# A change to a kernel

A Trainium2 kernel in raw Bass. Each change is traced through the code before it is run; then its result is given, and at the end why.

## The inputs

From the reference program:

~~~python
D_MODEL = 1024
BATCH = 1
SEQ = 512
DEPTH = 1
DEC_BATCH = 8
DEC_SEQ = 1
PAST_LEN = 256
PAGE_SIZE = 128
N_META = 16
MIX_WIDTH = D_MODEL
H_M = 4
D_V_M = MIX_WIDTH // 2 // H_M
D_QK_M = D_V_M // 2
H_DA = 4
D_V_DA = MIX_WIDTH // 2 // H_DA
D_QK_DA = D_V_DA // 2
CHUNK = 128
Q_BLOCK = 128
N_GROUPS = 4
EXPERTS_PER_GROUP = 8
N_EXPERTS = N_GROUPS * EXPERTS_PER_GROUP
TOP_K_IN_GROUP = 2
D_EXPERT = D_MODEL // 4
EPS = 1e-6
FORGET_BIAS = 3.0
PROJ_SIZES = (H_M * D_QK_M, H_M * D_QK_M, H_M * D_V_M, H_M * D_V_M, H_M, H_M,
              H_DA * 2 * D_QK_DA, H_DA * 2 * D_QK_DA, H_DA * D_V_DA)
PROJ_WIDTH = sum(PROJ_SIZES)
kernel_name = 'hymba_mlstm_diffattn_hmoe_step'
~~~

The reference program's inputs, by name, type and shape:

~~~text
x_prompt: float32 [1, 512, 1024]
x_sample: float32 [8, 1, 1024]
cache_k: float32 [1, 20, 128, 4, 128]
cache_v: float32 [1, 20, 128, 4, 128]
state_C: float32 [1, 8, 4, 128, 64]
state_n: float32 [1, 8, 4, 64]
state_m: float32 [1, 8, 4]
page_table: int32 [8, 2]
meta_tokens: float32 [16, 1024]
norm_mix: float32 [1, 1024]
w_in: float32 [1, 1024, 3080]
b_gates: float32 [1, 8]
head_norm_m: float32 [1, 128]
lambda_q1: float32 [1, 64]
lambda_k1: float32 [1, 64]
lambda_q2: float32 [1, 64]
lambda_k2: float32 [1, 64]
head_norm_da: float32 [1, 128]
w_out: float32 [1, 1024, 1024]
norm_ffn: float32 [1, 1024]
w_group: float32 [1, 1024, 4]
b_group: float32 [1, 4]
w_router: float32 [1, 1024, 32]
b_router: float32 [1, 32]
w_gate_e: float32 [1, 32, 1024, 256]
w_up_e: float32 [1, 32, 1024, 256]
w_down_e: float32 [1, 32, 256, 1024]
norm_final: float32 [1024]
~~~

## The kernel

This version passes the check below. Parts that the changes do not touch are left out, as marked.

~~~python
import math
from contextlib import ExitStack
import concourse.bass as bass
from concourse import mybir
D = 1024
SEQ = 512
NMETA = 16
NDEC = 8
PAST = 256
PAGE = 128
NPAGES = PAST // PAGE
NPOOL = 20
H = 4
DQ = 64
DV = 128
NEXP = 32
NGRP = 4
EPG = NEXP // NGRP
DE = 256
KC = D // 128
FC = DE // 128
EPS = 1e-6
LAM_INIT = 0.8 - 0.6 * math.exp(-0.3 * 0)
NT = SEQ // 128
T4 = NT
S0 = 32
N4 = S0 + NDEC
TOK = SEQ + N4
NTILES = NT + 1
SLOTS = 64
PAIRS = NEXP // 2
ASSIGN = 2 * (SEQ + NMETA + NDEC)
XBLOCKS = (ASSIGN - 1) // SLOTS
XPAIRS = (XBLOCKS + 1) // 2 + 1
XBLOCKS = 2 * XPAIRS
XROW = NEXP * SLOTS
DUMP = XROW + XBLOCKS * SLOTS
GROWS = DUMP + 256
SECOND = 1024
assert TOK <= SECOND
NPAIRS = GROWS // 128
NOROW = 1 << 20
NOROOM = 4096
MAXQ = (SEQ + NMETA + NDEC) // SLOTS
STATIC = PAIRS + 1
LASTLY = (T4, 0, 1, 2, 3)
NSETS = 3
EARLY = NSETS
FULL = 10
TURNS = [(n, n) for n in range(FULL + 1)] + [(FULL, PAIRS)] + [(n, n) for n in range(FULL + 1, PAIRS)]
STATIC = len(TURNS)
LAST = {n: i for i, (n, c) in enumerate(TURNS)}
W_COLS = dict(mqk=0, mv=512, mo=1024, gates=1536, dq=1544, dk=2056, dv=2568)
BLOCKS = ["dv", "dq", "dk", "mqk", "mv", "mo", "wo0", "wo1"]
PROJ = BLOCKS[:6]
FEATURE = ("dq", "dk", "mqk")
UNITS = [(j, h) for j in (4, 0, 1, 2, 3) for h in range(H)]
def nrows(j):
    return 128 if j < NT else N4
def col(j):
    return 128 * j
def schedule():
    order = [("xt", 0), ("xt", 1)]
    for m in range(NT):
        order += [("acc", "dv", m)] + ([("xt", m + 2)] if m + 2 < NTILES else [])
    order += [("small", "dv")]
    def block(b):
        items = [("acc", b, m) for m in range(4)] + [("small", b)]
        if b != "dv" and b != "mo":
            items += [("ft", b)]
        if b == "dk":
            items += [("tok", "dk", j) for j in range(NT)]
        if b == "mqk":
            items += [("tok", "mk", j) for j in range(NT)]
        return items
    dk = block("dk")
    order += block("dq") + [("gates",)]
    for m in range(4):
        order += [dk[m], ("decscore", 2 * m), ("decscore", 2 * m + 1)] + ([("rowexp",)] if m == 1 else [])
    order += dk[4:] + [("rows",)]
    mqk, mv, mo = block("mqk"), block("mv"), block("mo")
    back = [("rct",)] + mqk[:1] + [("decsm",)] + mqk[1:] + [("dect",)] + mv[:1] + [("decmix",)] + mv[1:3] + [("decmix2",)]
    back += mv[3:4] + [("decsel",)] + mv[4:] + mo[:2]
    halves = lambda items: [part for i in items for part in ([("pre",) + i[1:], i] if i[0] == "acc" else [i])]
    back = halves(back)
    work = {"pre": 4, "acc": 4, "small": 4, "decmix": 3, "decmix2": 3}
    done, selected = 0, False
    total = sum(work.get(i[0], 1) for i in back)
    whole, normed, prev = [], None, None
    for n, u in enumerate(UNITS):
        if prev:
            order.append(("tp",) + prev)
        order.append(("qk",) + u)
        if normed is not None:
            order.append(("ona", normed))
        while back and (n == len(UNITS) - 1 or done + work.get(back[0][0], 1) / 2 < total * (n + 1) / len(UNITS)):
            done += work.get(back[0][0], 1)
            selected |= back[0][0] == "decsel"
            order.append(back.pop(0))
        if normed is not None:
            order.append(("oa", normed))
            normed = None
        if prev:
            order.append(("pv",) + prev)
            whole += [prev[0]] if prev[1] == H - 1 else []
        if selected and whole and n < len(UNITS) - 1:
            normed = whole.pop(0)
            order.append(("hsa", normed))
        prev = u
    inner = tuple(i[1] for i in order if i[0] == "hsa")
    outer = [j for j in range(NTILES) if j not in inner]
    fill = iter(halves(mo[2:4]) + mo[4:] + [("wa", j, half) for j in range(NT) for half in range(2)] + [("wa", T4, 0)])
    more = lambda: [next(fill)]
    sig = iter([("sig", j, half) for j in range(NTILES) for half in range(2)])
    gate = lambda: [next(sig)]
    norm = lambda kind: [(kind, j) for j in outer]
    order += [("decay", 0)] + more() + [("tp",) + prev, ("mqk_s", 0)] + more() + [("pv",) + prev] + norm("hsa")
    order += [("decay", 1), ("mpa", 0)] + gate() + more() + [("mqk_s", 1)] + norm("ona") + more() + [("mpb", 0), ("decay", 2)]
    order += norm("oa") + gate() + more() + [("mpa", 1)] + gate() + more() + [("mqk_s", 2)] + gate() + more()
    order += [("mpb", 1), ("decay", 3), ("mdec1",)] + more() + [("mpa", 2)] + gate() + more() + [("mqk_s", 3), ("wsk",)] + more()
    order += [("mpb", 2)] + gate() + more() + [("mpa", 3)] + gate() + more() + [("mdec2",), ("mpb", 3)] + more()
    order += [("hs", 0), ("hs", 1)] + gate() + [("on", 0)] + gate() + [("hs", 2), ("on", 1), ("cfin",)] + more()
    order += gate() + [("ot", 0)]
    assert not list(fill) and not list(sig)
    for j in range(NTILES):
        order += [(k, j + d) for k, d in (("hs", 3), ("on", 2), ("ot", 1)) if j + d < NTILES]
        norm = [("rt", j - 1), ("xn", j - 1)] if j else []
        order += norm + [("wo", j, 0)] if j == T4 else [("wo", j, 0)] + norm
        order += [("wo", j, 1)] if j < T4 else []
        order += [("logit", j - 1)] if j else []
        order += [("mdec3",)] if j == 2 else []
    order += [("rt", T4), ("xn", T4), ("logit", T4), ("rank",), ("invert",), ("order",), ("weights",)]
    return order
ORDER = schedule()
def small_bank(b):
    return "a0" if b == "mo" else "t"
def last_half(item):
    return item[0] == "wo" and (item[2] == 1 or item[1] == T4)
def banks_of(item):
    kind = item[0]
    if kind == "xt":
        return ("Sa",) if item[1] % 2 == 0 else ("Sb",)
    if kind == "acc":
        return ("a%d" % (item[2] % 2),)
    if kind in ("wo", "wa"):
        return ("a%d" % item[2],)
    if kind == "small":
        return (small_bank(item[1]),)
    if kind == "tp":
        return ("t", "m") if item[1] < NT else ("m",)
    if kind == "tok":
        return ("pt"[item[2] % 2],)
    if kind == "rt":
        return ("Sb" if item[1] < T4 else "Sa",)
    return {"ot": ("Sa",), "gates": ("t", "p"), "ft": ("p",),
            "rct": ("t",), "decsm": ("t",), "dect": ("p",), "decmix": ("t",), "decmix2": ("p",), "decsel": ("t",), "qk": ("Sa", "Sb"), "pv": ("p",),
            "mqk_s": ("Sa", "Sb"), "mpa": ("t",), "mpb": ("p",), "oa": ("t",), "mdec2": ("t",), "cfin": ("t",),
            "logit": ("t",), "rank": ("p",), "invert": ("t",)}.get(kind, ())
def fillings():
    count, nth = {}, {}
    for item in ORDER:
        for b in banks_of(item):
            region = b.rstrip("2")
            nth[item, b] = count.get(region, 0)
            count[region] = count.get(region, 0) + 1
    return nth, count
NTH, TOTAL = fillings()
NCONST = 15
NFIN = 5
def counted(match, base=0):
    return {item: base + n + 1 for n, item in enumerate(i for i in ORDER if match(i))}
RSQ = counted(lambda i: i[0] in ("hsa", "hs") or last_half(i), NTILES)
SUMS = counted(lambda i: i[0] in ("hsa", "hs"))
NORMED = counted(lambda i: i[0] in ("ona", "on"))
INNER = [i for i in ORDER[:ORDER.index(("decay", 0))] if i[0] == "hsa"]
OFF = [0, 512, 896, 1152]
def build(nc, x_prompt, x_sample, cache_k, cache_v, state_C, state_n, state_m, page_table, meta_tokens,
# ... lines 178 to 182 left out
    ALU, ACT, AX = mybir.AluOpType, mybir.ActivationFunctionType, mybir.AxisListType
    ctx = ExitStack()
    with ctx:
        def sb(name, shape, dt=f32):
            return ctx.enter_context(nc.sbuf_tensor(name, shape, dt))
        def sem(name):
            return ctx.enter_context(nc.semaphore(name))
        def dram(name, shape):
            return nc.dram_tensor(name, shape, f32, kind="Internal").ap()
# ... lines 192 to 199 left out
        XHT = sb("XHT", [128, 2 * NTILES * D + KC * TOK])
        X = XHT[:, 0:NTILES * D].rearrange("p (j d) -> p j d", d=D)
        HO = XHT[:, NTILES * D:2 * NTILES * D].rearrange("p (j d) -> p j d", d=D)
        hT = XHT[:, 2 * NTILES * D:].rearrange("p (k t) -> p k t", t=TOK)
        WS = sb("WS", [128, 18432])
        FT = sb("FT", [128, 12 * TOK])
        DVt = sb("DVt", [128, NTILES, H * DV])
        MVA = sb("MVA", [128, NTILES, H, DV + 1])
        MO = sb("MO", [128, NTILES, H * DV])
        MK = sb("MK", [128, NTILES, H * DQ])
# ... lines 210 to 222 left out
        RC = sb("RC", [128, NTILES, 68])
# ... lines 224 to 252 left out
        mqkT = FT[:, 8 * TOK:12 * TOK].rearrange("p (m t) -> p m t", t=TOK)
        feat = {"dq": dqT, "dk": dkT, "mqk": mqkT}
        hn = [HO[:, 0, :], HO[:, 1, :]]
        tokst = [HO[:, n // 2, 512 * (n % 2):512 * (n % 2) + 512] for n in range(6)]
        blkslot = [WS[:, 4096 * s:4096 * (s + 1)].rearrange("p (k n) -> p k n", n=512) for s in range(3)]
        SC = WS[:, 12288:18432]
        GB = SC[:, 0:H * TOK].rearrange("p (h t) -> p h t", t=TOK)
        WTs = [(SC[:, o:o + 1280], SC[0:NMETA, o + 1280:o + 1280 + TOK]) for o in (2208, 4040)]
        P2 = [SC[:, o:o + 2 * 528].rearrange("p (m s) -> p m s", m=2) for o in (2208, 4040)]
        AT = SC[:, 5096:5096 + 640].rearrange("p (b t) -> p b t", t=128)
        R = SC[:, 4040:4040 + TOK]
# ... lines 264 to 273 left out
        qring = [MVA[:, n, :, :].rearrange("p h d -> p (h d)")[:, 0:512] for n in range(NTILES)] + [kring[4]]
        vring = kring[:4] + [HO[:, n, 0:512] for n in range(4)]
        C0 = WS[:, 8192:8192 + 2048].rearrange("p (b d) -> p b d", d=DQ)
        QB = WS[:, 10240:10240 + 2048].rearrange("p (b d) -> p b d", d=DQ)
        dvflat = DVt[:, :, :].rearrange("p a b -> p (a b)")
        sqd, junk2 = dvflat[:, 0:D], dvflat[:, D:2 * D]
        bank = [ctx.enter_context(nc.psum_tensor("bank%d" % n, [128, 512], f32)) for n in (0, 1)]
        Sps = ctx.enter_context(nc.psum_tensor("scores", [128, 2, 1024], f32))
        pt_, pp_ = (ctx.enter_context(nc.psum_tensor(n, [128, 512], f32)) for n in ("bank_t", "bank_p"))
        PS = {"a0": bank[0], "a1": bank[1], "t": pt_, "p": pp_, "m": Sps[:, 1, 896:1024]}
# ... lines 284 to 307 left out
        q_in = [sem("q_in%d" % n) for n in range(6)]
        vpage_in = [sem("vpage_in%d" % n) for n in range(8)]
        page_used = sem("page_used")
        vpage_used = sem("vpage_used")
        pages_ready, ptab_in = sem("pages_ready"), sem("ptab_in")
        qk64_in = sem("qk64_in")
# ... lines 314 to 347 left out
        XG = [DVt[:, 0:2, :].rearrange("p a b -> p (a b)"), DVt[:, 2:4, :].rearrange("p a b -> p (a b)")]
        mvflat = MVA[:, :, :, :].rearrange("p a b c -> p (a b c)")
        YO = [mvflat[:, 0:D], mvflat[:, D:2 * D]]
        hflat = XHT[:, 2 * NTILES * D:]
        xT = [hflat[:, 2048 + 1024 * s:3072 + 1024 * s].rearrange("p (k t) -> p k t", t=128) for s in range(2)]
        SG = [dvflat[:, 2048 + 256 * s:2304 + 256 * s] for s in range(2)]
        AB = [mvflat[:, 2048 + 256 * s:2304 + 256 * s] for s in range(2)]
# ... lines 355 to 358 left out
        def piece(n):
            at[0] += n
            return moflat[:, at[0] - n:at[0]]
        L = Lt[:, :, :]
# ... lines 363 to 369 left out
        MM = piece(96).bitcast(bf16)
# ... lines 371 to 374 left out
        GONE = piece(NPAIRS)
        CX = piece(32 * MAXQ)
# ... lines 377 to 392 left out
        def onehots(lo, pairs):
            inp = mvscr[:, lo:lo + 640].bitcast(bf16).rearrange("p (n r) -> p n r", r=128)
            hit = mvscr[:, lo + 640:lo + 640 + 10 * pairs].rearrange("p (n a) -> p n a", n=10)
            out = mvscr[:, lo + 640 + 10 * pairs:lo + 640 + 20 * pairs].bitcast(bf16).rearrange("p (n o a) -> p n o a", n=10, o=2)
            return inp, hit, out
        first_onehots = onehots(1100, EARLY)
        later_onehots = onehots(0, NPAIRS - EARLY)
        TE = sb("TE", [1, XBLOCKS + 1], i32)
        TP = nold[0:1, 0, 0:NEXP].bitcast(i32)
        pw = sb("pw", [128, 2, NTILES])
        YG = [WS[:, 2 * D * j:2 * D * (j + 1)].rearrange("p (c d) -> p c d", c=2) for j in range(NTILES)]
        def before(eng, item, b):
            if NTH[item, b]:
                eng.wait_ge(freed[b.rstrip("2")], NTH[item, b])
        def after(eng, item, b):
            eng.wait_ge(filled[b.rstrip("2")], NTH[item, b] + 1)
        def drained(eng, item, b):
            eng.wait_ge(freed[b.rstrip("2")], NTH[item, b] + 1)
        def reuse(eng, done, turns):
            if not (isinstance(turns, int) and turns == 0):
                eng.wait_ge(done, turns)
        def count(kind, *rest):
            n = 0
            for item in ORDER:
                if item[0] == kind:
                    n += 1
                    if item[1:] == rest:
                        return n
        def further_blocks(eng):
            return eng.value_load(TE[0:1, XBLOCKS:XBLOCKS + 1], min_val=0, max_val=XBLOCKS)
        def further(eng, more, pair):
            with eng.If(more > 2):
                with eng.Fori(1, XPAIRS) as i:
                    with eng.If(more > 2 * i):
                        pair(i)
        DEC = [(b, p) for b in range(NDEC) for p in range(NPAGES)]
        UIDX = {u: n for n, u in enumerate(UNITS)}
        block = ctx.enter_context(nc.Block())
        @block.sync
        def _(sp):
# ... lines 433 to 445 left out
            def load_x(j):
                sp.dma_start(X[:, j, :], x_prompt[0, 128 * j:128 * (j + 1), :]).then_inc(x_in[j], 16)
            def load_block(n):
                b = BLOCKS[n]
                if n >= 3:
                    sp.wait_ge(block_used, n - 2)
                src = (w_out[0].rearrange("(k p) n -> p k n", k=KC)[:, :, 512 * int(b[2]):512 * int(b[2]) + 512]
                       if b[:2] == "wo" else
                       w_in[0].rearrange("(p k) n -> p k n", k=KC)[:, :, W_COLS[b]:W_COLS[b] + 512])
                sp.dma_start(blkslot[n % 3], src).then_inc(block_in[n % 3], 16)
            def gate(w, e):
                sp.dma_start(Wgu[w][:, 0], w_gate_e[0, e].rearrange("(p k) n -> p k n", k=KC)).then_inc(gate_in[w // 2], 16)
            def up(w, e):
                sp.dma_start(Wgu[w][:, 1], w_up_e[0, e].rearrange("(p k) n -> p k n", k=KC)).then_inc(up_in[w // 2], 16)
            def down(w, e):
                sp.dma_start(Wdn[w], w_down_e[0, e].rearrange("(p f) n -> p f n", f=FC)).then_inc(dn_in[w // 2], 16)
# ... lines 462 to 475 left out
            for item in ORDER:
# ... lines 477 to 479 left out
                if kind == "small":
# ... lines 481 to 496 left out
                    elif item[1] == "dv":
# ... lines 498 to 502 left out
                        sp.dma_start(v_sample[0, :, 0].rearrange("t h d -> t (h d)"),
                                     DVt[S0:N4, T4, :]).then_inc(v_out, 16)
                    elif item[1] == "mqk":
                        sp.dma_start(dec_mq, MQ4[S0:N4]).then_inc(dm_out, 16)
                        sp.dma_start(dec_mk, MK[S0:N4, T4, :]).then_inc(dm_out, 16)
                elif kind == "decscore" and item[1] + len(qring) < NDEC:
                    b = item[1]
                    sp.wait_ge(page_used, NPAGES * (b + 1))
                    sp.dma_start(qring[b], dec_q[b + len(qring)].partition_broadcast(128)).then_inc(q_in[b], 16)
                elif kind == "tok":
                    name, j = item[1:]
                    if name == "dk":
# ... lines 515 to 522 left out
                elif kind == "rows":
                    sp.wait_ge(g_out, 16)
                    sp.wait_ge(squares, NTILES)
                    sp.dma_start(GB, g_rows.rearrange("h t -> (h t)").partition_broadcast(128)
                                 .rearrange("p (h t) -> p h t", t=TOK)).then_inc(g_in, 16)
                elif kind == "dect":
                    sp.wait_ge(dec_coef, 1)
                    sp.dma_start(dec_ps.rearrange("(r a) -> r a", a=1), Sq[:, PAST:PAST + 1],
# ... lines 531 to 565 left out
                elif kind == "xn":
# ... lines 567 to 571 left out
                    if j == 3:
# ... lines 573 to 575 left out
                        down(3, 3)
                elif kind == "ot" and item[1] == 0:
                    after(sp, ("mpb", H - 1), "p")
                    after(sp, ("wa", T4, 0), "a0")
# ... lines 580 to 582 left out
                elif kind == "cfin":
# ... lines 584 to 587 left out
                    sp.dma_start(gfin, norm_final.partition_broadcast(128)).then_inc(gfin_in, 16)
            sp.wait_ge(block_used, len(BLOCKS))
            gate(2, 2)
            gate(3, 3)
# ... lines 592 to 604 left out
            def next_gate_up(n):
                ids[n] = [sp.value_load(TP[0:1, 2 * n + u:2 * n + u + 1], min_val=0, max_val=NEXP - 1) for u in range(2)]
                sp.wait_ge(gate_filled, LAST[n - NSETS] + 1)
                for u in range(2):
                    gate(2 * (n % NSETS) + u, ids[n][u])
                sp.wait_ge(gu_filled, LAST[n - NSETS] + 1)
                for u in range(2):
                    up(2 * (n % NSETS) + u, ids[n][u])
# ... lines 613 to 627 left out
                def both(load, signal):
                    load(0, ids[0])
                    with sp.If(second > 0):
                        load(1, ids[1])
                    with sp.If(second < 1):
                        sp.nop().then_inc(signal[0], 16)
# ... lines 634 to 642 left out
            for j in range(NT):
                for c in range(2):
                    sp.dma_start(YG[j][:, c], src[128 * j:128 * (j + 1), c]).then_inc((x_back, y_in)[c][j], 16)
            for n, j in enumerate(LASTLY):
                if j < NT:
                    for half in range(2):
# ... lines 649 to 658 left out
        def _(pool):
            steps = [0]
            def link(ins):
                steps[0] += 1
                ins.then_inc(pool_step, 1)
                pool.wait_ge(pool_step, steps[0])
# ... lines 665 to 673 left out
            def decode_masks():
                for m, o in ((mask1, 0), (mask2, 16)):
                    link(pool.memset(m[:, :], 0.0))
                    for g in range(4):
                        link(pool.affine_select(out=m[:, :], in_=m[:, :], compare_op=ALU.not_equal, fill=1.0,
                                                base=-(36 * g + o), pattern=[[-1, H]], channel_multiplier=1))
                link(pool.memset(sel[:, :], 0.0))
                for g in range(4):
                    for h in range(H):
                        link(pool.affine_select(out=sel[:, S0:N4], in_=sel[:, S0:N4], compare_op=ALU.not_equal, fill=1.0,
                                                base=-(32 * g + h), pattern=[[-H, NDEC]], channel_multiplier=1))
                pool.nop().then_inc(sel_made, 1)
            def rsqrt(dst, src, width, wait_sem, wait_val):
                pool.wait_ge(wait_sem, wait_val)
                link(pool.tensor_scalar(dst, src, 1.0 / width, EPS, ALU.mult, ALU.add))
                n = dst.shape[1]
                pool.tensor_tensor(dst, dst, neghalf[0:dst.shape[0], 0:n], ALU.pow).then_inc(rsq, 1)
                roots[0] += 1
                pool.wait_ge(rsq, roots[0])
            for j in range(NTILES):
                n = nrows(j)
                rsqrt(rr[0:n, j:j + 1], ss[0:n, j:j + 1], D, squares, j + 1)
            link(pool.memset(maskneg[:, :], 0.0))
            link(pool.memset(ones[:, :], 1.0))
            link(pool.affine_select(out=maskneg[:, :], in_=maskneg[:, :], compare_op=ALU.is_ge, fill=-1e30,
                                    base=0, pattern=[[-1, 128]], channel_multiplier=1))
            link(pool.affine_select(out=tri[:, :], in_=ones[:, :], compare_op=ALU.is_gt, fill=0.0,
                                    base=0, pattern=[[1, 128]], channel_multiplier=-1))
            link(pool.iota(pidx[:, :], [[0, 1]], base=0, channel_multiplier=1))
            link(pool.iota(iscr[:, 0:8], [[-1, 8]], base=8, channel_multiplier=0))
            link(pool.tensor_copy(kiota[:, :], iscr[:, 0:8]))
            link(pool.iota(iscr[:, 0:MAXQ], [[SLOTS, MAXQ]], base=SLOTS, channel_multiplier=0))
            link(pool.tensor_copy(qiota[:, :], iscr[:, 0:MAXQ]))
            link(pool.iota(iscr[:, 0:32], [[1, 32]], base=0, channel_multiplier=0))
            link(pool.tensor_copy(eidx[:, :], iscr[:, 0:32]))
            link(pool.iota(iscr[:, 0:XBLOCKS], [[1, XBLOCKS]], base=0, channel_multiplier=0))
            link(pool.tensor_copy(xiota[:, :], iscr[0:1, 0:XBLOCKS]))
            link(pool.iota(iscr[:, :], [[1, 128]], base=0, channel_multiplier=0))
            link(pool.tensor_copy(riota[:, :], iscr[:, :]))
            link(pool.iota(iscr[:, 0:NPAIRS], [[128, NPAIRS]], base=0, channel_multiplier=0))
            link(pool.tensor_copy(piota[:, :], iscr[:, 0:NPAIRS]))
            link(pool.iota(iscr[:, 0:2 * NTILES], [[SECOND // 128, 2], [1, NTILES]], base=1, channel_multiplier=0))
            link(pool.tensor_copy(tokf[:, :], iscr[:, 0:2 * NTILES]))
            link(pool.memset(valid[:, 0:NT], 1.0))
            link(pool.memset(valid[:, NT:], 0.0))
            link(pool.memset(valid[0:NMETA, NT:], 1.0))
            link(pool.memset(valid[S0:N4, NT:], 1.0))
            pool.nop().then_inc(const_made, 1)
            def gather(dst, cache, b, p, signal):
                pool.indirect_dma_start(
                    dst, None, cache[0].rearrange("n t h d -> (n t) (h d)"),
                    bass.IndirectOffsetOnAxis(ap=pages[:, b * NPAGES + p:b * NPAGES + p + 1].bitcast(u32), axis=0))\
                    .then_inc(signal, 16)
            pool.wait_ge(pages_ready, 1)
            for n, (b, p) in enumerate(DEC):
                if n >= 4:
                    pool.wait_ge(page_used, n - 3)
                gather(kring[n % 4], cache_k, b, p, page_in[n % 4])
                if n == 3:
                    decode_masks()
            for n, (b, p) in enumerate(DEC):
                if n < 4:
                    pool.wait_ge(page_used, n + 13)
                elif n == 4:
                    pool.wait_ge(tok_out, 16 * 6)
                    pool.wait_ge(rows_exp, 1)
                elif n >= 8:
                    pool.wait_ge(vpage_used, n - 7)
                gather(vring[n % 8], cache_v, b, p, vpage_in[n % 8])
            for item in ORDER:
                kind = item[0]
                if kind == "decay":
                    h = item[1]
                    WT, WTm = WTs[h % 2]
                    pool.wait_ge(decay_made, h + 1)
                    for i in range(NT):
                        blk = WT[:, OFF[i]:OFF[i] + 128]
                        link(pool.affine_select(out=blk, in_=blk, compare_op=ALU.is_ge, fill=0.0, base=0,
                                                pattern=[[1, 128]], channel_multiplier=-1))
                    pool.affine_select(out=WTm[:, 0:NMETA], in_=WTm[:, 0:NMETA], compare_op=ALU.is_ge, fill=0.0, base=0,
                                       pattern=[[1, NMETA]], channel_multiplier=-1).then_inc(decay_masked, 1)
                    pool.wait_ge(decay_masked, h + 1)
                elif kind in ("hsa", "hs"):
                    j = item[1]
                    n = nrows(j)
                    heads = slice(4, 8) if kind == "hsa" else slice(0, 4)
                    rsqrt(rr8[0:n, j, heads], ss8[0:n, j, heads], DV, sums_ready, SUMS[item])
                elif last_half(item):
                    j = item[1]
                    n = nrows(j)
                    rsqrt(rr[0:n, 5 + j:6 + j], ss[0:n, 5 + j:6 + j], D, squares, NTILES + j + 1)
            pool.wait_ge(ids_ready, 1)
            pool.wait_ge(xrow_out, 16 * NTILES)
            def fetch(i):
                s = i % 2
                c = TURNS[i][1]
                if i >= EARLY:
                    pool.wait_ge(ids_ready, 2)
                if i >= 2:
                    pool.wait_ge(xt_filled, i - 1)
                pool.indirect_dma_start(XG[s], None, tok_rows,
                                        bass.IndirectOffsetOnAxis(ap=slot_ids[:, c, 0:1].bitcast(u32), axis=0),
                                        bounds_check=TOK - 1, oob_is_err=False).then_inc(xg_in[s], 16)
            def store(i):
                s = i % 2
                c = TURNS[i][1]
                pool.wait_ge(y0, i + 1)
                pool.wait_ge(y1, i + 1)
                pool.indirect_dma_start(out_rows, bass.IndirectOffsetOnAxis(ap=slot_ids[:, c, 1:2].bitcast(u32), axis=0),
                                        YO[s], None, bounds_check=2 * SECOND - 1, oob_is_err=False).then_inc(y_out[s], 16)
            for i in range(3):
                fetch(i)
# ... lines 786 to 798 left out
            def further_pair(i):
# ... lines 800 to 802 left out
                pool.indirect_dma_start(XG[0], None, tok_rows,
                                        bass.IndirectOffsetOnAxis(ap=row_ids[:, :].bitcast(u32), axis=0),
                                        bounds_check=TOK - 1, oob_is_err=False).then_inc(xg_in[0], 16)
                pool.wait_ge(y0, y_due)
                pool.wait_ge(y1, y_due)
# ... lines 808 to 811 left out
                pool.indirect_dma_start(out_rows, bass.IndirectOffsetOnAxis(ap=out_ids[:, :].bitcast(u32), axis=0),
                                        YO[0], None, bounds_check=2 * SECOND - 1, oob_is_err=False).then_inc(y_out[0], 16)
                pool.wait_ge(y_out[0], out_due)
                pool.reg_add(out_due, out_due, 16)
            more = further_blocks(pool)
            further(pool, more, further_pair)
            pool.nop().then_inc(all_out, 1)
            for k, j in enumerate(LASTLY):
                n = nrows(j)
                rsqrt(rr[0:n, 10 + j:11 + j], ss[0:n, 10 + j:11 + j], D, fsq, k + 1)
        @block.scalar
        def _(act):
            steps = [0]
            def link(ins):
                steps[0] += 1
                ins.then_inc(act_step, 1)
                act.wait_ge(act_step, steps[0])
# ... lines 829 to 841 left out
            def copy(dst, src, scale=1.0):
                return act.activation(dst, src, ACT.Copy, scale=scale)
            for item in ORDER:
                kind = item[0]
                if kind == "gates":
# ... lines 847 to 856 left out
                    act.activation(rE[:, :], rE[:, :], ACT.Ln, bias=1.0).then_inc(rows_ln, 1)
                elif kind == "acc":
                    b, m = item[1:]
                    after(act, item, "a%d" % (m % 2))
                    src = PS["a%d" % (m % 2)]
                    if b in FEATURE:
                        scale = DQ ** -0.5 if b == "dq" or (b == "mqk" and m >= 2) else 1.0
                        ins = copy(feat[b][:, m, 0:512], src[:, :], scale)
                    elif b == "dv":
                        ins = copy(DVt[:, m, :], src[:, :])
                    elif b == "mv":
                        if m == 0:
                            act.wait_ge(page_used, len(DEC))
                        ins = copy(MVA[:, m, :, 0:DV], src[:, :].rearrange("p (h d) -> p h d", d=DV))
                    else:
                        if m == 0:
                            after(act, ("decsel",), "t")
                        ins = act.activation(MO[:, m, :], src[:, :], ACT.Exp, scale=-1.0)
                    ins.then_inc(freed["a%d" % (m % 2)], 1)
                elif kind == "small":
                    b = item[1]
                    r = small_bank(b)
                    after(act, item, r)
                    for u in range(2):
# ... lines 881 to 884 left out
                        elif b == "dk":
                            ins = copy(tokst[1][0:N4, cols], src)
                        elif b == "mqk":
                            ins = copy(MK[0:N4, T4, :], src, DQ ** -0.5) if u else copy(MQ4, src)
                        elif b == "dv":
                            ins = copy(DVt[0:N4, T4, cols], src)
                        elif b == "mv":
                            ins = copy(MVA[0:N4, T4, 2 * u:2 * u + 2, 0:DV], src.rearrange("p (h d) -> p h d", d=DV))
                        else:
                            ins = act.activation(MO[0:N4, T4, cols], src, ACT.Exp, scale=-1.0)
                    ins.then_inc(freed[r], 1)
                elif kind == "ft":
                    b = item[1]
                    after(act, item, "p")
                    src = PS["p"][:, 0:4 * N4].rearrange("p (m t) -> p m t", t=N4)
                    copy(vT4[:, :, :] if b == "mv" else feat[b][:, :, 512:TOK], src).then_inc(freed["p"], 1)
                elif kind == "tok":
                    name, j = item[1:]
                    r = "pt"[j % 2]
# ... lines 904 to 909 left out
                elif kind == "rowexp":
# ... lines 911 to 915 left out
                    act.activation(lam[:, 2:4], lam[:, 0:2], ACT.Exp).then_inc(lam_exp, 1)
                elif kind == "rct":
                    after(act, item, "t")
                    copy(RC[:, 0:NT, :], PS["t"][:, 0:NT * 68].rearrange("p (j r) -> p j r", r=68))
                    copy(RC[0:N4, T4, :], PS["t"][0:N4, NT * 68:NTILES * 68]).then_inc(freed["t"], 1)
                elif kind == "decsm":
                    act.wait_ge(dec_max, 1)
                    act.activation(Sq[:, 0:PAST + 1], Sq[:, 0:PAST + 1], ACT.Exp, bias=dcol[:, 1:2],
                                   accum_out=dcol[:, 2:3]).then_inc(dec_exp, 1)
                elif kind == "qk":
# ... lines 926 to 930 left out
                    P = P2[u % 2]
# ... lines 932 to 944 left out
                elif kind == "pv":
# ... lines 946 to 953 left out
                    act.activation(HO[0:n, j, 512 + DV * h:512 + DV * (h + 1)], PS["p"][0:n, 0:DV], ACT.Copy,
                                   scale=rsum[0:n, UIDX[j, h]:UIDX[j, h] + 1]).then_inc(freed["p"], 1)
                elif kind == "decay":
                    h = item[1]
                    WT, WTm = WTs[h % 2]
# ... lines 959 to 972 left out
                elif kind == "cfin":
                    after(act, item, "t")
                    copy(cfin, PS["t"][:, 0:H * DQ].rearrange("p (h d) -> p h d", d=DQ))
                    copy(nfin, PS["t"][0:1, 256:512]).then_inc(freed["t"], 1)
                elif kind in ("hsa", "hs"):
                    j = item[1]
                    n = nrows(j)
                    if SUMS[item] > 1:
                        act.wait_ge(sums_ready, SUMS[item] - 1)
                    if kind == "hsa":
                        drained(act, ("pv", j, H - 1), "p")
                        drained(act, ("decsel",), "t")
                        after(act, ("decmix2",), "p")
                    else:
# ... lines 987 to 1024 left out
            def first_half(i):
                s = i % 2
                act.wait_ge(dn_filled, i + 1)
                if i >= 2:
                    act.wait_ge(y_out[s], 16 * (i // 2))
                copy(YO[s][:, 0:512], Sps[:, 0, 0:512]).then_inc(y0, 1)
# ... lines 1031 to 1042 left out
            def further_pair(i):
                act.wait_ge(gu_filled, i + STATIC)
                act.activation(SG[0], PS["p"][:, 0:DE], ACT.Silu).then_inc(silu_done, 1)
                act.wait_ge(at_filled, i + STATIC)
                copy(aT[0], Sps[:, 1, 512:768].rearrange("p (f t) -> p f t", t=128)).then_inc(at_evac, 1)
                act.wait_ge(dn_filled, i + STATIC)
                copy(YO[0][:, 0:512], Sps[:, 0, 0:512]).then_inc(y0, 1)
# ... lines 1050 to 1060 left out
        def _(dve):
            v = nc.vector
            steps = [0]
            def link(ins):
                steps[0] += 1
                ins.then_inc(dve_step, 1)
                dve.wait_ge(dve_step, steps[0])
# ... lines 1068 to 1087 left out
            def tbanks(item):
                if banks_of(item) == ("a0", "a1"):
                    return [("a0", bank[0]), ("a1", bank[1])]
                b = banks_of(item)[0]
                return [(b, Sps[:, b == "Sb", 0:512]), (None, Sps[:, b == "Sb", 512:1024])]
# ... lines 1093 to 1164 left out
            def mask_products(b, m, dst):
                dve.wait_ge(sel_made, 1)
                after(dve, item, b)
                v.tensor_tensor(dst.rearrange("p (h d) -> p h d", d=DV), PS[b][:, :].rearrange("p (h d) -> p h d", d=DV),
                                m[:, :, None].to_broadcast([128, H, DV]), ALU.mult).then_inc(freed[b], 1)
# ... lines 1170 to 1183 left out
            def rows_found(pairs):
                n = pairs.stop - pairs.start
                tile, row = PS["t"][:, 0:n], PS["t"][:, n:2 * n]
                gone = GONE[:, pairs]
                link(v.tensor_scalar(gone, tile, 0.0, float(NOROW), ALU.is_equal, ALU.mult))
                link(v.scalar_tensor_tensor(gone, tile, 128.0, gone, ALU.mult, ALU.add))
                link(v.tensor_tensor(slot_ids[:, pairs, 1], gone, row, ALU.add))
                return v.tensor_scalar(slot_ids[:, pairs, 0], slot_ids[:, pairs, 1], NOROW | SECOND - 1, None, ALU.bitwise_and)
            for item in ORDER:
# ... lines 1193 to 1244 left out
                elif kind == "decscore":
# ... lines 1246 to 1254 left out
                    if b == NDEC - 1:
                        dve.wait_ge(page_used, len(DEC))
                        link(v.memset(MVA[:, :, :, DV:DV + 1], 1.0))
                elif kind == "decsm":
# ... lines 1259 to 1288 left out
                elif kind == "qk":
# ... lines 1290 to 1294 left out
                    P = P2[u % 2]
# ... lines 1296 to 1317 left out
                elif kind in ("mpa", "mpb"):
                    h = item[1]
                    if item == ("mpa", 0):
                        dve.wait_ge(sums_ready, len(INNER))
                    b = "t" if kind == "mpa" else "p"
                    after(dve, item, b)
# ... lines 1324 to 1341 left out
                elif kind in ("ona", "on"):
                    j = item[1]
                    n = nrows(j)
                    att = kind == "ona"
                    dve.wait_ge(rsq, RSQ["hsa" if att else "hs", j])
                    ho = HO[0:n, j, 512:1024] if att else HO[0:n, j, 0:512]
                    hd = ho.rearrange("p (u d) -> p u d", d=DV)
# ... lines 1349 to 1391 left out
                    def first(onehot, vals, best, width, tmp):
                        bw = lambda a: a[:, :, None].to_broadcast([128, NTILES, width])
                        link(v.tensor_tensor(tmp, vals, bw(best), ALU.is_equal))
                        link(v.tensor_tensor(tmp, tmp, kiota[:, None, 0:width].to_broadcast([128, NTILES, width]), ALU.mult))
                        link(v.tensor_reduce(key, tmp, AX.X, ALU.max))
                        link(v.tensor_tensor(onehot, tmp, bw(key), ALU.is_equal))
# ... lines 1398 to 1505 left out
            def late_rows():
                gsum, ex, p1 = c5[1], c5[5], c5[7]
                dve.wait_ge(gexp, 2)
                link(v.tensor_reduce(gsum, Gx, AX.X, ALU.add))
                link(v.tensor_scalar(p1, ex, 1.0, None, ALU.add))
                link(v.tensor_tensor(p1, p1, gsum, ALU.mult))
                link(v.reciprocal(pw[:, 0, :], p1))
                link(v.tensor_tensor(pw[:, 1, :], pw[:, 0, :], ex, ALU.mult))
                dve.wait_ge(late_filled, 1)
                rows_found(slice(EARLY, NPAIRS)).then_inc(ids_ready, 1)
            def rows_in(dst):
                for half in range(2):
                    ins = v.tensor_tensor(dst[:, 4 * half:4 * half + 4, :],
                                          bank[half][:, :].rearrange("p (k t) -> p k t", t=128),
                                          gffn[:, 4 * half:4 * half + 4, None].to_broadcast([128, 4, 128]), ALU.mult)
                return ins
            def rows_of(i):
                s = i % 2
                dve.wait_ge(xt_filled, i + 1)
                if i >= 2:
                    dve.wait_ge(gu_filled, i - 1)
                rows_in(xT[s]).then_inc(xt_evac, 1)
            def second_half(i):
                s = i % 2
                dve.wait_ge(dn_filled, i + 1)
                if i >= 2:
                    dve.wait_ge(y_out[s], 16 * (i // 2))
                v.tensor_copy(YO[s][:, 512:1024], Sps[:, 0, 512:1024]).then_inc(y1, 1)
            def finish(k):
                j = LASTLY[k]
                r = slice(0, 128) if j < NT else slice(S0, N4)
                dve.wait_ge(rsq, 4 * NTILES + k + 1)
                if k == 0:
                    dve.wait_ge(gfin_in, 16)
                for c in ((slice(0, D),) if j == T4 else (slice(0, 512), slice(512, D))):
                    v.scalar_tensor_tensor(X[r, j, c], X[r, j, c], rr[r, 10 + j:11 + j], gfin[r, c],
                                           ALU.mult, ALU.mult).then_inc(yfin, 1)
# ... lines 1543 to 1556 left out
            def further_pair(i):
                dve.wait_ge(xt_filled, i + STATIC)
                rows_in(xT[0]).then_inc(xt_evac, 1)
                dve.wait_ge(silu_done, i + STATIC)
                v.tensor_tensor(AB[0], SG[0], PS["p"][:, DE:2 * DE], ALU.mult).then_inc(act_done, 1)
                dve.wait_ge(dn_filled, i + STATIC)
                v.tensor_copy(YO[0][:, 512:1024], Sps[:, 0, 512:1024]).then_inc(y1, 1)
# ... lines 1564 to 1582 left out
        def _(pe):
            def transpose_rows(rows, item, j):
                n = nrows(j)
                names = banks_of(item)
                for half in range(2):
                    b = names[min(half, len(names) - 1)]
                    if half == 0 or len(names) == 2:
                        before(pe, item, b)
                    dst = bank[half][:, :] if len(names) == 2 else Sps[:, b == "Sb", 512 * half:512 * half + 512]
                    for k in range(4):
                        mm = pe.transpose(dst[:, 128 * k:128 * k + n], rows[0:n, 4 * half + k:D:KC], ident[0:n, 0:n])
                    if len(names) == 2 or half == 1:
                        mm.then_inc(filled[b], 1)
            def find_rows(buffers, pairs):
                in_onehot, _, pair_onehot = buffers
                for n in range(10):
                    mm = pe.matmul(PS["t"][:, 0:2 * pairs], in_onehot[:, n, :],
                                   pair_onehot[:, n].rearrange("p o a -> p (o a)"), start=(n == 0), stop=(n == 9))
                return mm
            def mix_values(dst, rows):
                before(pe, item, dst)
                for b in rows:
                    for p in range(NPAGES):
                        n = b * NPAGES + p
                        pe.wait_ge(vpage_in[n % 8], 16 * (n // 8 + 1))
                        mm = pe.matmul(PS[dst][32 * (b % 4):32 * (b % 4) + 32, :], Wd[:, p, :], vring[n % 8],
                                       start=(p == 0), stop=(p == NPAGES - 1))
                    if b % 4 < 3:
                        mm.then_inc(vpage_used, 2)
                    else:
                        mm.then_inc(filled[dst], 1)
                        after(pe, item, dst)
                        pe.nop().then_inc(vpage_used, 2)
            for item in ORDER:
                kind = item[0]
# ... lines 1618 to 1700 left out
                elif kind == "decsm":
                    pe.wait_ge(page_used, len(DEC))
                    before(pe, item, "t")
                    for p in range(NPAGES):
# ... lines 1705 to 1744 left out
                elif kind == "tp":
                    j, h = item[1:]
                    n = 128 if j < NT else NMETA
                    P = P2[UIDX[j, h] % 2]
# ... lines 1749 to 1813 left out
                elif kind == "oa":
                    j = item[1]
                    n = nrows(j)
                    pe.wait_ge(ho_ready, NORMED["ona", j])
                    before(pe, item, "t")
                    for k in range(4):
# ... lines 1820 to 1900 left out
            def rows_out(src):
                for k in range(KC):
                    mm = pe.transpose(bank[k // 4][:, 128 * (k % 4):128 * (k % 4) + 128], src[:, k:D:KC], ident[:, :])
                return mm
            def gate_up(gu, rows, w, due):
                for g, (loaded, done) in enumerate(((gate_in, gate_filled), (up_in, gu_filled))):
                    pe.wait_ge(loaded[w // 2], due)
                    for k in range(KC):
                        for u in range(2):
                            mm = pe.matmul(gu[64 * u:64 * u + 64, DE * g:DE * g + DE], rows[:, k, 64 * u:64 * u + 64],
                                           Wgu[w + u][:, g, k, :], start=(k == 0), stop=(k == KC - 1))
                    mm.then_inc(done, 1)
            def turned(src):
                for f in range(FC):
                    mm = pe.transpose(Sps[:, 1, 512 + 128 * f:640 + 128 * f], src[:, f:DE:FC], ident[:, :])
                return mm
            def down(act_t, w):
                for half in range(2):
                    for f in range(FC):
                        for u in range(2):
                            mm = pe.matmul(Sps[64 * u:64 * u + 64, 0, 512 * half:512 * half + 512],
                                           act_t[:, f, 64 * u:64 * u + 64],
                                           Wdn[w + u][:, f, 512 * half:512 * half + 512],
                                           start=(f == 0), stop=(f == FC - 1))
                return mm
            def xt(i):
                pe.wait_ge(xg_in[i % 2], 16 * (i // 2) + 16)
                if i:
                    pe.wait_ge(xt_evac, i)
                rows_out(XG[i % 2]).then_inc(xt_filled, 1)
            def dn(i):
                n = TURNS[i][0]
                w = 2 * (n % NSETS)
                pe.wait_ge(at_evac, i + 1)
                if i:
                    pe.wait_ge(y0, i)
                    pe.wait_ge(y1, i)
                pe.wait_ge(dn_in[n % NSETS], 32 * (n // NSETS) + 32)
                down(aT[i % 2], w).then_inc(dn_filled, 1)
# ... lines 1940 to 1963 left out
            def further_pair(i):
                pe.wait_ge(xg_in[0], 16 * i + 16 * ((STATIC + 1) // 2))
                rows_out(XG[0]).then_inc(xt_filled, 1)
                pe.wait_ge(xt_evac, i + STATIC)
                gate_up(PS["p"], xT[0], 0, 32 * i + 32 * ((PAIRS + NSETS - 1) // NSETS))
                pe.wait_ge(act_done, i + STATIC)
                turned(AB[0]).then_inc(at_filled, 1)
                pe.wait_ge(at_evac, i + STATIC)
                pe.wait_ge(dn_in[0], 32 * i + 32 * ((PAIRS + NSETS - 1) // NSETS))
                down(aT[0], 0).then_inc(dn_filled, 1)
# ... lines 1974 to 1977 left out
_INS = ["x_prompt", "x_sample", "cache_k", "cache_v", "state_C", "state_n", "state_m", "page_table", "meta_tokens",
# ... lines 1979 to 1981 left out
_OUTS = [(1, SEQ, D), (NDEC, 1, D), (1, 1, NMETA + SEQ, H, 2 * DQ), (1, 1, NMETA + SEQ, H, DV), (1, 1, H, DV, DQ),
         (1, 1, H, DQ), (1, 1, H), (1, NDEC, 1, H, 2 * DQ), (1, NDEC, 1, H, DV), (1, NDEC, H, DV, DQ),
         (1, NDEC, H, DQ), (1, NDEC, H)]
def kernel(**inputs):
# ... lines 1986 to 1990 left out
    for name in _INS:
        a = _np.ascontiguousarray(inputs[name])
        arrays["in_" + name] = a
        args.append(nc.dram_tensor("in_" + name, a.shape, mybir.dt.from_np(a.dtype), kind="ExternalInput").ap())
    for i, shape in enumerate(_OUTS):
        args.append(nc.dram_tensor("out_%d" % i, shape, mybir.dt.float32, kind="ExternalOutput").ap())
# ... lines 1997 to 2000 left out
~~~

## The check

Each version is built for the chip and then run in the instruction-level simulator with its race detector on. The run must end, and the outputs must be finite and agree with the reference within bounds. A version can fail by a data race, a semaphore race, a deadlock, NaN or inf, wrong values, a read of memory that it has not written, or a refusal by the build. The simulator fills memory that was never written with NaN and refuses most reads of bytes that still belong to an earlier tile.

## Change 1, to the kernel above

~~~diff
--- before.py
+++ after.py
@@ -79,34 +79,36 @@
         order += [dk[m], ("decscore", 2 * m), ("decscore", 2 * m + 1)] + ([("rowexp",)] if m == 1 else [])
     order += dk[4:] + [("rows",)]
     mqk, mv, mo = block("mqk"), block("mv"), block("mo")
-    back = [("rct",)] + mqk[:1] + [("decsm",)] + mqk[1:] + [("dect",)] + mv[:1] + [("decmix",)] + mv[1:3] + [("decmix2",)]
-    back += mv[3:4] + [("decsel",)] + mv[4:] + mo[:2]
     halves = lambda items: [part for i in items for part in ([("pre",) + i[1:], i] if i[0] == "acc" else [i])]
-    back = halves(back)
-    work = {"pre": 4, "acc": 4, "small": 4, "decmix": 3, "decmix2": 3}
-    done, selected = 0, False
-    total = sum(work.get(i[0], 1) for i in back)
-    whole, normed, prev = [], None, None
-    for n, u in enumerate(UNITS):
+    a, b, c = halves(mqk[:4]), halves(mv[:4]), halves(mo[:2])
+    small = {m[4][1]: [m[4]] for m in (mqk, mv)}
+    ft = {m[5][1]: [m[5]] for m in (mqk, mv)}
+    tok = [[i] for i in mqk[6:]]
+    beside = [[("rct",)] + a[:1], a[1:2] + [("decsm",)], a[2:3], a[3:4], a[4:5], a[5:6], a[6:7], a[7:] + small["mqk"],
+              b[:1] + ft["mqk"] + tok[0], b[1:2] + tok[1] + tok[2], b[2:3] + tok[3] + [("dect",)], b[3:4],
+              [("decmix",)] + b[4:5], b[5:6], [("decmix2",)] + b[6:7], b[7:] + [("decsel",)],
+              c[:1] + small["mv"], c[1:2] + ft["mv"], c[2:3], c[3:]]
+    whole, summed, normed, prev = [], None, None, None
+    for u, work in zip(UNITS, beside):
         if prev:
             order.append(("tp",) + prev)
         order.append(("qk",) + u)
-        if normed is not None:
-            order.append(("ona", normed))
-        while back and (n == len(UNITS) - 1 or done + work.get(back[0][0], 1) / 2 < total * (n + 1) / len(UNITS)):
-            done += work.get(back[0][0], 1)
-            selected |= back[0][0] == "decsel"
-            order.append(back.pop(0))
+        if summed is not None:
+            order.append(("ona", summed))
+        order += work
         if normed is not None:
             order.append(("oa", normed))
-            normed = None
+        normed, summed = summed, None
         if prev:
             order.append(("pv",) + prev)
             whole += [prev[0]] if prev[1] == H - 1 else []
-        if selected and whole and n < len(UNITS) - 1:
-            normed = whole.pop(0)
-            order.append(("hsa", normed))
+        ready = [j for j in whole if j != T4 or ("decsel",) in order]
+        if ready and u != UNITS[-1]:
+            summed = ready[0]
+            whole.remove(summed)
+            order.append(("hsa", summed))
         prev = u
+    order += [("oa", normed)] if normed is not None else []
     inner = tuple(i[1] for i in order if i[0] == "hsa")
     outer = [j for j in range(NTILES) if j not in inner]
     fill = iter(halves(mo[2:4]) + mo[4:] + [("wa", j, half) for j in range(NT) for half in range(2)] + [("wa", T4, 0)])
@@ -731,18 +733,20 @@
                 gather(kring[n % 4], cache_k, b, p, page_in[n % 4])
                 if n == 3:
                     decode_masks()
-            for n, (b, p) in enumerate(DEC):
+            for n, (b, p) in enumerate(DEC[:8]):
                 if n < 4:
                     pool.wait_ge(page_used, n + 13)
                 elif n == 4:
                     pool.wait_ge(tok_out, 16 * 6)
                     pool.wait_ge(rows_exp, 1)
-                elif n >= 8:
-                    pool.wait_ge(vpage_used, n - 7)
-                gather(vring[n % 8], cache_v, b, p, vpage_in[n % 8])
+                gather(vring[n], cache_v, b, p, vpage_in[n])
             for item in ORDER:
                 kind = item[0]
-                if kind == "decay":
+                if kind == "decmix":
+                    for n, (b, p) in enumerate(DEC[8:]):
+                        pool.wait_ge(vpage_used, n + 1)
+                        gather(vring[n], cache_v, b, p, vpage_in[n])
+                elif kind == "decay":
                     h = item[1]
                     WT, WTm = WTs[h % 2]
                     pool.wait_ge(decay_made, h + 1)
~~~

### Trace

**Step 1, the hunks.**
- Hunk 1, in `schedule()`, replaces the proportional filling of the attention units by a fixed table `beside` of 20 lists. The table holds the `mqk` and `mv` items, the first two `mo` items, `rct`, `decsm`, `dect`, `decmix`, `decmix2` and `decsel`.
- The same hunk lets `("hsa", j)` be emitted before `decsel` when `j != T4`, delays `oa` by one unit, and adds a trailing `oa`. Every count from `NTH`, `RSQ`, `SUMS`, `NORMED` and `INNER` follows the new `ORDER`. Banks touched: `a0`, `a1`, `t`, `p`.
- Hunk 2, in the Pool program, splits the V gathers. `DEC[:8]` stays ahead of the `ORDER` loop, and `DEC[8:]` goes to the `decmix` item. It touches `vring`, `vpage_in` and `vpage_used`.

**Step 2, is the table complete?** `halves(mqk[:4])` has 8 entries, `halves(mv[:4])` has 8, and `halves(mo[:2])` has 4. The slices `a[:1]` to `a[7:]`, `b[:1]` to `b[7:]` and `c[:1]` to `c[3:]` take each once. `small` and `ft` are taken from `m[4]` and `m[5]`, and `mqk[6:]` gives four `tok` items, all placed. The rows hold 8 + 4 + 4 + 4 = 20 lists against 20 units, so `zip` drops nothing. `fill` still begins at `mo[2:4]`, so its assert is unaffected.

**Step 3, where does each `hsa` land?** `UNITS` is j=4 at n=0..3, j=0 at 4..7, j=1 at 8..11, j=2 at 12..15, j=3 at 16..19.
- n=4: `pv(4,3)` is appended and `whole=[4]`. `decsel` is not in `order`, so `ready=[]`.
- n=8: `pv(0,3)` is appended and `whole=[4,0]`. `ready=[0]`, so `("hsa",0)` is appended at the end of n=8.
- n=12: `pv(1,3)`, then `("hsa",1)`.
- n=15: the row `b[7:] + [("decsel",)]` puts `decsel` in the order, then `("hsa",4)`.
- n=16: `pv(2,3)`, then `("hsa",2)`.

`ona` follows one unit later and `oa` two units later, so no `normed` is lost: for j=2 `ona` is at n=17 and `oa` at n=18. Four `hsa` items make `INNER` 4. The new fact is that `hsa 0` now stands before `decmix` (n=12), `decmix2` (n=14) and `decsel` (n=15). The old code had `if selected and whole`, which forbade that.

**Step 4, does the Activation engine's `hsa` tolerate that order?** Its lines are untouched:
`if kind == "hsa":` / `drained(act, ("pv", j, H - 1), "p")` / `drained(act, ("decsel",), "t")` / `after(act, ("decmix2",), "p")`.
The condition is on the kind only, not on j. So at `hsa 0`, the Activation engine waits until `freed["t"]` reaches `NTH[decsel,"t"]+1`, and until `filled["p"]` reaches `NTH[decmix2,"p"]+1`. Both belong to items six or seven units later. The hunk header of the second hunk shifts lines by two only, the growth of hunk 1, so no other edit adjusts this. The waits stand in the instruction stream, and everything after `hsa 0` in this program waits behind them.

**Step 5, can `decmix2` be filled while that wait stands?** On the Tensor engine `mix_values` for `decmix2` runs `pe.wait_ge(vpage_in[n % 8], 16 * (n // 8 + 1))`. Batches 4 to 7 give n=8..15, so a value of 32 is needed on each of the eight semaphores. The first eight gathers give 16 each. The second 16 comes from the new loop:
`if kind == "decmix":` / `pool.wait_ge(vpage_used, n + 1)` / `gather(vring[n], cache_v, b, p, vpage_in[n])`.
Pool walks `ORDER`, and `("hsa",0)` at n=8 precedes `decmix` at n=12. At that item Pool runs `rsqrt(..., sums_ready, SUMS[item])`, with `SUMS` of `hsa 0` equal to 1, the first of them. Which statement raises `sums_ready` is left out. The Activation engine's line `act.wait_ge(sums_ready, SUMS[item] - 1)` shows the count advancing once per such item. If the sums come from the Activation `hsa` after its waits, the cycle is: Activation waits for `decmix2`, the Tensor engine for the second pages, Pool for the sums, the sums for Activation.

**Step 6, is there a cycle that does not lean on that unseen increment?** Take bank `p`. Between `hsa 0` and `decmix2` stand `pv` items for units 8 to 12, each a filling of `p`. The printed Activation code drains each: `act.activation(HO[...], PS["p"][0:n, 0:DV], ACT.Copy, ...).then_inc(freed["p"], 1)`. The first of these, `pv(1,0)`, is appended at n=9, after `hsa 0` in the Activation stream, so it is not executed. For `decmix2`, `mix_values` begins with `before(pe, item, dst)`, which is `eng.wait_ge(freed["p"], NTH[decmix2,"p"])`. That count includes the `pv(1,0)` to `pv(1,3)` drains. Activation cannot give them until `filled["p"]` passes `decmix2`, and the Tensor engine cannot start `decmix2` until they are given. All of this is printed.

**Step 7, the other wait.** `freed["t"]` for `decsel` also counts `tok mk 1` in n=9, as `"pt"[1]` is `t`. The Activation program holds the `tok` branch, with the body partly left out, so that drain also seems to lie behind `hsa 0`. It points the same way as step 6.

**Step 8, does anything fail before n=8's end?** Question: do the moved items break an order among the first eight units? `rct` still comes first. `decsm` is at n=1, after `rct` and one `pre` half. `small` of `mqk` is at n=7, with `ft` and `tok` at n=8. All banks are counted from the same `ORDER` by every engine, so fillings and drains agree. `dect` stays after the `tok` items and before `decmix`. The bodies of `qk`, `tp` and `pre` are partly left out, and nothing printed shows an unordered access there.

**Step 9, the moved gathers alone.** In the new loop, n runs 0..7 with waits 1..8. The old waits were `n - 7` for n=8..15, also 1..8. `vring[n]` and `vpage_in[n]` equal the old `n % 8` indices. The loop itself is equivalent; its fault is only that it sits behind Pool's `hsa 0`. Moving it makes the stall wider, not different.

**Step 10, weighing.** The finding of step 6 holds on every schedule, because it follows from program order on two queues and from semaphore counts. No wrong value can be shown earlier, since the streams halt in the middle of attention, before any late output. The forecast is a hang: the Activation engine stops at `("hsa",0)`, the Tensor engine stops at or before `decmix2`, and Pool, if step 5's reading is right, stops at the same `hsa`.

Verdict before the run: it deadlocks (chance of passing: 4 in 100).

### Result

The version deadlocked.

~~~text
DeadlockException: Deadlock detected!
simulate(): machine quiescent with 15 timeline(s) still parked — deadlock:
  Core 0: ACT waits for DVE, DVE waits for ACT.
  The program has branches, so an instruction said to be still to come may never run.
  Core 0: ACT is stuck at I-1686 (EventSemaphore, just before kernel.py:1002): freed_t (Sem111) is 13 and must be >= 26. DVE I-2544 (TensorTensor, kernel.py:1172) would add 1, but comes 33 instructions after I-2486, where DVE is stuck; 33 more instructions would add to it.
  Core 0: DVE is stuck at I-2486 (EventSemaphore, just before kernel.py:1307): freed_Sa (Sem109) is 12 and must be >= 13. ACT I-1696 (Activation, kernel.py:936) would add 1, but comes 7 instructions after I-1686, where ACT is stuck; 20 more instructions would add to it.
  Core 0: PL is stuck at I-1097 (TensorScalarPtr, kernel.py:690): sums_ready (Sem134) is 0 and must be >=
~~~

## Trying a fix

Steps 4, 6 and 7 found it. ACT, likely at `drained(act, ("decsel",), "t")`, sees freed_t at 13 of 26; DVE needs freed_Sa 13 from ACT. Pool's cut line shows sums_ready 0. The `j != T4` exemption set it off; emission must respect the kind-wide waits, which may guard unseen scratch.

~~~diff
--- before.py
+++ after.py
@@ -103,5 +103,5 @@
             order.append(("pv",) + prev)
             whole += [prev[0]] if prev[1] == H - 1 else []
-        ready = [j for j in whole if j != T4 or ("decsel",) in order]
+        ready = whole if ("decsel",) in order else []
         if ready and u != UNITS[-1]:
             summed = ready[0]
~~~

The four `hsa` items now fall at units 15 to 18 for j = 4, 0, 1, 2, all after `decsel`, so their waits name earlier items; Pool reaches its moved gathers first. `INNER` stays 4, and the trailing `oa` serves j=2. The fixed table, the later `oa` and the split gathers remain. A risk is a second fault from moved items or from `oa` two units late, in left-out bodies; the counts from `NTH`, `RSQ`, `SUMS`, `NORMED` and `INNER` all follow `ORDER`, so a pass is likely. Chance of passing: 83 in 100.

The patched version passed the check.

The run confirms that emitting every `hsa` after `decsel` removes the deadlock and that no second fault showed in the simulator; the patched version was not run on a chip. The patch cures the fault. It gives up `hsa` for j=0 and 1 ahead of `decsel`, and keeps the table, the later `oa` and the split gathers, which were not run alone. That the waits "may guard unseen scratch" was a guess at left-out lines.

## Why change 1 failed

The rule comes from the code: a wait must not precede, in its own stream, work on which the increment it waits for depends. Before the change, `if selected and whole` kept every `hsa` behind `decsel`, and so behind `decmix2`. A chip would hang as well; the Trainium skill's page on debugging hangs lists unsatisfiable semaphore waits.

The trace in hindsight. Steps 3, 4 and 6 decided it. The call of `mix_values` for `decmix2` is left out, so step 6's "All of this is printed" says too much. Step 6 closes the cycle through bank `p`; the message shows the earlier wait, on `decsel` in `t`, which step 4 named and step 7 leaned towards. Counted over the new `ORDER`, `decsel` is the 26th filling of `t` and 13 stand before `hsa 0`, which are the two numbers in the message. The message closes its cycle through `Sa`, which no step named: DVE needs one more drain of `Sa`, and ACT gives it only behind the wait.

Step 8 is false once and incomplete once. "`ft` and `tok` at n=8" holds for `tok[0]` only: `tok[1]` and `tok[2]` are at 9, `tok[3]` at 10. "After `rct` and one `pre` half" omits `a[1]`, the `acc` half that also precedes `decsm`.

Steps 5 and 7 rested partly on left-out lines. The result settles that Pool waits for `sums_ready`; which statement raises it stays unseen. Step 9 is borne out in part: the patched version passed with the gathers still at `decmix`, because each `hsa` now comes after that item in Pool's stream.

To carry over. When a schedule change moves an item ahead of another, check every engine's unchanged waits in that item's branch, whether they name an item or give a count, for an increment that now depends on work behind the wait. Look above all at waits that apply to every index.
